# A change to a kernel

A Trainium2 kernel in Tile. Each change is traced through the code before it is run; then its result is given, and at the end why.

## The inputs

From the reference program:

~~~python
D_MODEL = 1024
BATCH = 1
SEQ = 256
DEPTH = 2
HEAD_DIM = 64
A_HEADS = 8
B_HEADS = 4
C_HEADS = 4
A_WIDTH = A_HEADS * HEAD_DIM
B_WIDTH = B_HEADS * HEAD_DIM
C_WIDTH = C_HEADS * HEAD_DIM
MIX_WIDTH = A_WIDTH + B_WIDTH + C_WIDTH
MOBA_BLOCK = 256
MOBA_TOPK = 3
MOBA_QCHUNK = 128
RET_CHUNK = 256
MLSTM_CHUNK = 128
PAD_MULT = 256
CONV_K = 4
RMS_EPS = 1e-6
HEAD_NORM_EPS = 1e-5
ROPE_BASE = 10000.0
SPLIT_SIZES = [A_WIDTH] * 4 + [B_WIDTH] * 4 + [C_WIDTH] * 5 + [C_HEADS, C_HEADS]
N_IN = sum(SPLIT_SIZES)
DEPTH_2 = 1
GRID_W = 64
D_MIX = D_MODEL
N_Q_HEADS = 8
N_KV_HEADS = 2
GQA_GROUP = N_Q_HEADS // N_KV_HEADS
ATTN_W = N_Q_HEADS * HEAD_DIM
KV_W = N_KV_HEADS * HEAD_DIM
LRU_W = D_MIX - ATTN_W
LRU_BLOCKS = 8
LRU_BW = LRU_W // LRU_BLOCKS
LRU_C = 8.0
CONV_W = 4
CONV_PAD_L = 2
ROPE_THETA = 10000.0
ROPE_HALF = HEAD_DIM // 2
Q_BLOCK = 128
N_EXPERTS = 32
TOP_K = 4
D_FF = D_MODEL
SWIGLU_ALPHA = 1.702
SWIGLU_LIMIT = 7.0
MOE_BLOCK = 256
NORM_EPS = 1e-5
def setup_inputs(seed=0):
    out = dict(first_inputs(seed))
    for name, value in second_inputs(seed + 1).items():
        if name != "x":
            out[name + "_2"] = value
    return out
def setup_inputs(seed=0):
    import zlib
    import numpy as np
    out = dict(_drawn_inputs(seed))
    spreads = {}
    factors = {'b_gate_2': 8.0, 'b_up_2': 24.172, 'b_down_2': 8.0}
    for name, (base, spread) in spreads.items():
        noise = np.random.default_rng([zlib.crc32(name.encode()), seed]).standard_normal(out[name].shape)
        drawn = base * np.exp(spread * noise) if base else spread * noise
        out[name] = __import__('jax').numpy.asarray(drawn.astype(out[name].dtype))
    for name, factor in factors.items():
        out[name] = (out[name] * factor).astype(out[name].dtype)
    return out
~~~

## The kernel

This version passes the check below. Parts that the changes do not touch are left out, as marked.

~~~python
from collections import deque
from contextlib import ExitStack
import numpy as np
import concourse.bass as bass
import concourse.tile as tile
from concourse import mybir
F32 = mybir.dt.float32
F32R = mybir.dt.float32r
I32 = mybir.dt.int32
AF = mybir.ActivationFunctionType
OP = mybir.AluOpType
AX = mybir.AxisListType
NEG = -1e30
CAP = 64
LOOK = 3
def _cols(v):
    return np.asarray(v).reshape(-1, 128).T
def _col_layout():
# ... lines 19 to 25 stand in the diff
    return at, off
COLS, NCOLS = _col_layout()
ROWS = {"final": (0, 1024), "final2": (1024, 1024), "gb0": (2048, 8), "gb1": (2056, 8), "qg": (2064, 64),
        "kg": (2128, 64), "br": (2192, 32)}
NROWS = 2224
CST = {}
def _constants():
    f = np.float32
    p = np.arange(128)
    parts = []
    def add(name, a):
        a = np.asarray(a, f).reshape(128, -1)
        CST[name] = (sum(b.shape[1] for b in parts), a.shape[1])
        parts.append(a)
    add("ident", np.eye(128))
    slopes = np.exp2(f(-8.0) * np.arange(1, 9, dtype=f) / f(8)).astype(f)
    def bias(q, k):
# ... lines 43 to 54 left out
    th = (f(1) / (f(10000.0) ** np.linspace(0, 1, 32, dtype=f))).astype(f)
# ... lines 56 to 63 left out
    add("slot", np.tile(np.arange(64), 2)[None, :] + np.zeros((128, 1)))
    add("owner", np.where(p[:, None] // 32 == p[None, :] // 32, p[:, None] % 32, -1))
    return np.ascontiguousarray(np.concatenate(parts, axis=1), dtype=f)
# ... lines 67 to 71 left out
def _prep(i):
# ... lines 73 to 101 left out
    def put(name, v, off=0):
        v = _cols(v)
        c[:, COLS[name][0] + off:COLS[name][0] + off + v.shape[1]] = v
    for l in range(2):
# ... lines 106 to 108 left out
        put(f"cw{l}", a["conv_w"][l])
        put(f"cb{l}", a["conv_b"][l])
    put("n1g", a["norm1_g_2"][0])
    put("final", a["final_norm_w"])
    put("cw2", a["conv_w_2"][0])
    put("cb2", a["conv_b_2"][0])
    put("ba", a["lru_ba_2"][0])
    put("bi", a["lru_bi_2"][0])
    put("lam", a["lru_lam_2"][0])
    put("og", a["attn_out_g_2"][0])
# ... lines 119 to 124 stand in the diff
    z["x"] = np.ascontiguousarray(a["x"].reshape(2, 128, 1024).transpose(1, 0, 2))
    z["const"] = CONST
    return {k: np.ascontiguousarray(v) for k, v in z.items()}
class _Chains:
    def __init__(self):
        self.now, self.chains = 0, []
    def add(self, *steps, after=None):
        if after is not None and after in self.chains:
            after[0].extend(steps)
            return after
        self.chains.append([deque(steps), self.now + steps[0][0]])
        return self.chains[-1]
# ... lines 137 to 142 left out
    def step(self, c):
# ... lines 144 to 148 left out
    def finish(self, c):
        while c in self.chains:
            self.step(c)
# ... lines 152 to 154 left out
def _build(tc, T, out):
    nc = tc.nc
    V, S, G, PE = nc.vector, nc.scalar, nc.gpsimd, nc.tensor
    ctx = ExitStack()
    keep = ctx.enter_context(tc.tile_pool(name="keep", bufs=1))
    small = ctx.enter_context(tc.tile_pool(name="small", bufs=2))
    big = ctx.enter_context(tc.tile_pool(name="big", bufs=1))
    def slot(i, dt=F32):
        return big.tile([128, 2048], dt, name=f"s{i}")
    order, seq = [], []
    def sections(prefix, secs, pairs):
        for n, _, c in secs:
# ... lines 167 to 169 left out
        at = {}
# ... lines 171 to 181 left out
    nsec = len(order)
    for e in range(32):
        order += [(n, (e, h), 512) for n in ("w_gate_2", "w_up_2", "w_down_2") for h in range(4)]
    free, loaded, nxt = deque(), {}, [0]
    def give(*slots):
        free.extend(slots)
        while free and nxt[0] < len(order):
            name, ix, n = order[nxt[0]]
# ... lines 190 to 202 left out
    for hf in range(2):
        nc.sync.dma_start(x[:, hf, :], T["x"][:, hf, :])
    nc.scalar.dma_start(cols, T["cols"])
    ident, before, slots, owner = (cst[:, o:o + 128] for o in range(0, 512, 128))
    give(0, 1, 2, 3)
    one = keep.tile([128, 256], F32, name="one")
    V.memset(one, 1.0)
    rbc = keep.tile([128, 256], F32, name="rbc")
    def col(name, j, n=1):
        return cols[:, COLS[name][0] + j:COLS[name][0] + j + n]
# ... lines 213 to 215 left out
    def load_row(d, name, q=None):
        o, n = ROWS[name]
        (q or nc.scalar).dma_start(d, T["rows"][0:1, o:o + n].to_broadcast([128, n]))
    def sm(name, *shape, dt=F32, bufs=None):
        return small.tile([128, *shape], dt, name=name, bufs=bufs or 2)
    def rsqrt(y, v, n, room=None):
        i, t = room or (sm("rs_i", 20, dt=I32)[:, :n], sm("rs_t", 20)[:, :n])
        V.tensor_scalar(i, v.bitcast(I32), 1, None, op0=OP.arith_shift_right)
        V.tensor_scalar(y.bitcast(I32), i, -1.0, float(0x5F3759DF), op0=OP.mult, op1=OP.add)
        for _ in range(3):
# ... lines 226 to 234 left out
        V.tensor_scalar(s, y, 2.0, None, op0=OP.add)
        V.reciprocal(s, s)
        V.tensor_tensor(s, s, y, op=OP.mult)
        V.tensor_tensor(s2, s, s, op=OP.mult)
# ... lines 239 to 241 left out
        V.scalar_tensor_tensor(p, p, 1.0, s, op0=OP.add, op1=OP.mult)
        V.tensor_scalar(p, p, 2.0, None, op0=OP.mult)
# ... lines 244 to 251 left out
    mid = p1.enter_context(tc.tile_pool(name="mid", bufs=2))
    def bank(tag, bufs=1):
        return ps.tile([128, 512], F32, name=tag, bufs=bufs)
# ... lines 255 to 260 left out
    def two(t):
        return t.rearrange("p (a b) -> p a b", a=2)
    def heads(t):
        return t.rearrange("p (h d) -> p h d", d=64)
    todo = _Chains()
    chunks, done, pos = deque(), {}, [0]
    def split_chunk():
# ... lines 268 to 280 left out
        (V if el == "V" else G).tensor_tensor(lo, w, h.bitcast(F32), op=OP.subtract)
        chunks.append((h, lo))
        done[i] = done.get(i, 0) + 1
        if done[i] == 2:
            release(i)
        pos[0] += 1
    def next_chunk():
# ... lines 288 to 297 stand in the diff
            h, lo = next_chunk()
            for k in range(2):
                kt = 2 * c + k
# ... lines 301 to 303 left out
                todo.turn()
        return t
    def sec_feat(a, s=None):
        t = [pj(s), pj(s)]
        for c in range(4):
            h, lo = next_chunk()
            for k in range(2):
# ... lines 311 to 314 left out
                    mm3(d, h[:, k, f], lo[:, k, f], a[0][:, kt, :], a[1][:, kt, :], kt == 0 and fb % 2 == 0, kt == 7)
                todo.turn()
        return [two(v) for v in t]
# ... lines 318 to 325 stand in the diff
        for i in range(2):
# ... lines 327 to 333 stand in the diff
        for kt in range(8):
            last[0] = PE.transpose(t[kt // 2][:, kt % 2, 128 * hf:128 * hf + 128], x[:, hf, 128 * kt:128 * kt + 128], ident)
        return t
    def x_stats(eps, junk, bc=True, on_act=False):
        ss, r, rh = sm("ss", 2), sm("rr", 2), sm("rh", 2)
        for hf in range(2):
            sum_sq(ss[:, hf:hf + 1], x[:, hf, :], junk[:, hf, :], hf or on_act)
        rstd(r, ss, 2, 1024, eps)
        V.tensor_scalar(rh, r, 0.5, None, op0=OP.mult)
# ... lines 343 to 345 left out
    def spread(r):
        def step():
            t = bank("tr")
# ... lines 349 to 355 stand in the diff
            if j == 2:
                todo.flush()
            for c in range(2):
                h, lo = next_chunk()
                for k in range(2):
                    for hf in range(2):
                        q = slice(128 * hf, 128 * hf + 128)
                        mm3(t[c][hf], yT[0][:, p + k, q], yT[1][:, p + k, q], h[:, k, :], lo[:, k, :], j + k == 0, False)
                    todo.turn()
        todo.flush()
        p, w = pairs[-1], [next_chunk(), next_chunk()]
        for hf in range(2):
# ... lines 368 to 372 left out
        for hf in range(2):
# ... lines 374 to 377 left out
        t = mid.tile([128, 512], F32, name="th")[:, :src.shape[-1]]
        S.activation(t, src, AF.Tanh, scale=0.5)
        V.scalar_tensor_tensor(dst, t, 1.0, src, op0=OP.add, op1=OP.mult)
    def gate2(dst, src, r):
        t = mid.tile([128, 512], F32, name="t2")[:, :src.shape[-1]]
        S.activation(t, src, AF.Copy, scale=r)
        silu2(dst, t)
    def head_norm(y, gate, dst):
        v, g = (u.rearrange("p a (h d) -> p (a h) d", d=64) for u in (y, gate))
        st = {}
        def centre():
            s1 = sm("hn1", 8)
            V.tensor_reduce(s1, v, axis=AX.X, op=OP.add)
            V.tensor_scalar(s1, s1, 1.0 / 64, None, op0=OP.mult)
            V.tensor_tensor(v, v, s1[:, :, None].to_broadcast([128, 8, 64]), op=OP.subtract)
            st["sq"] = mid.tile([128, 512], F32, name="t2")
            S.activation(st["sq"], y.rearrange("p a b -> p (a b)"), AF.Square)
        def scale():
            s2, r = sm("hn2", 8), sm("hn3", 8)
            V.tensor_reduce(s2, heads(st["sq"]), axis=AX.X, op=OP.add)
            rstd(r, s2, 8, 64, 1e-5)
            G.tensor_tensor(g, g, r[:, :, None].to_broadcast([128, 8, 64]), op=OP.mult)
        def gated():
            V.scalar_tensor_tensor(dst, y, 0.5, gate, op0=OP.mult, op1=OP.mult)
        return [(1, centre), (2, scale), (3, gated)]
    s21, s22, s23 = slot(21), slot(22), slot(23)
    decay, mask = s23[:, 0:1536].rearrange("p (h q) -> p h q", h=4), s23[:, 1536:1792]
# ... lines 405 to 419 left out
    def hybrid(l, xt):
        hT, yT = parts(8), parts(10)
        for kt in range(8):
# ... lines 423 to 425 left out
        ysrc = lambda kt, hf: y[:, hf, 128 * kt:128 * kt + 128]
        ygain = lambda kt: col(f"y{l}", kt - 4)
        four = lambda v: v.rearrange("p (a b) -> p a b", a=4)
        t13, t14, t15, t16, t17, t18 = (slot(i) for i in range(13, 19))
        cx, cz = four(t13[:, 0:1024]), four(t13[:, 1024:2048])
        rt, bT = two(t13[:, 0:1024]), four(t13[:, 1024:2048])
        cqk = four(t14[:, 0:1024])
# ... lines 433 to 436 left out
        co, bv, gB = two(t16[:, 0:512]), two(t16[:, 1024:1536]), two(t16[:, 1536:2048])
        wx, gC = t17[:, 0:1536].rearrange("p (h q) -> p h q", h=4), two(t17[:, 1536:2048])
        pp, hc = t18[:, 0:1536].rearrange("p (h q) -> p h q", h=4), two(t18[:, 1536:2048])
        hb = two(t14[:, 1024:1536])
        cv = s22[:, 1152:1672].rearrange("p (a h d) -> p a h d", a=2, h=4)
        st = {}
        def scores_T(pp, kT, qT, factor, w, k0):
            c0, n = (256, 128) if k0 else (0, 256)
            t = [sc(), sc()]
            for i in range(2):
                for b in range(2):
                    p = slice(64 * b, 64 * b + 64)
                    PE.matmul(t[b][:, n * i:n * i + n], kT[p, i, k0:k0 + 128], qT[p, i, k0:256], start=True, stop=True)
            for b in range(2):
                V.scalar_tensor_tensor(pp[:, b::2, c0:c0 + n], two(t[b][:, :2 * n]), factor, w[:, b::2, c0:c0 + n],
                                       op0=OP.mult, op1=OP.mult)
        def mix(pp, d, h, hf, v):
            PE.matmul(d, pp[:, h, 128 * hf:128 * hf + 128], v(0, h), start=True, stop=hf == 0)
            if hf:
# ... lines 456 to 462 stand in the diff
        def conv_act(i):
            silu2(t14[:, 512 * i:512 * i + 512], t13[:, 1024 + 512 * i:1536 + 512 * i])
        def gates1():
            f = st["gz"][:, :, 4:8]
            a, m = (sm(f"ga{k}", 2, 4) for k in range(2))
            V.scalar_tensor_tensor(a, f, -1.0, f, op0=OP.mult, op1=OP.max)
            S.activation(a, a, AF.Exp, scale=-1.0)
# ... lines 470 to 472 left out
        def gates2():
# ... lines 474 to 486 left out
        def gates3():
# ... lines 488 to 495 left out
        def gates4(i):
            t = two(sc())
            uc = st["uc"]
            for j in range(2):
                h = 2 * i + j
                PE.matmul(t[:, j, :], ident[0:4, h:h + 1].to_broadcast([4, 128]), st["sm"][:, 2, :], start=True, stop=True)
            for j in range(2):
                h = 2 * i + j
                V.scalar_tensor_tensor(wx[:, h, 0:256], t[:, j, :], uc[:, h:h + 1], mask, op0=OP.subtract, op1=OP.add)
                V.scalar_tensor_tensor(wx[:, h, 256:384], t[:, j, 128:256], uc[:, 4 + h:5 + h], mask[:, 0:128],
                                       op0=OP.subtract, op1=OP.add)
            S.activation(wx[:, 2 * i:2 * i + 2, :], wx[:, 2 * i:2 * i + 2, :], AF.Exp, scale=-1.0)
# ... lines 508 to 523 left out
        def b_mix():
# ... lines 525 to 573 left out
        for hf in range(2):
# ... lines 575 to 577 left out
        t = sec_feat(hT)
        rb = rbc[:, None, :].to_broadcast([128, 2, 256])
        for i in range(2):
            V.tensor_tensor(cx[:, 2 * i:2 * i + 2, :], t[i], rb, op=OP.mult)
        c_conv = todo.add(*[(1, lambda b=b: conv(b)) for b in range(2)], (1, lambda: conv_act(0)),
                          *[(1, lambda b=b: conv(b)) for b in range(2, 4)], (1, lambda: conv_act(1)))
        t = sec_tok(hT, 264)
        gz = sm("gz", 2, 8)
        st["gz"] = gz
# ... lines 587 to 596 stand in the diff
            s, o = heads(t[hf]), heads(rt[:, hf, :])
            cs = rcos[:, None, 64 * hf:64 * hf + 64].to_broadcast([128, 8, 64])
            sn = rsin[:, None, 64 * hf:64 * hf + 64]
            r1 = mid.tile([128, 512], F32, name="t2")
            V.scalar_tensor_tensor(o, s, r[:, hf:hf + 1], cs, op0=OP.mult, op1=OP.mult)
            for a, b in ((0, 32), (32, 0)):
# ... lines 603 to 611 stand in the diff
        for hf in range(2):
            S.activation(bv[:, hf, :], t[hf][:, 0:256], AF.Copy, scale=r[:, hf:hf + 1])
            gate2(gB[:, hf, :], t[hf][:, 256:512], r[:, hf:hf + 1])
# ... lines 615 to 621 stand in the diff
        t = sec_feat(hT)
        for i in range(2):
            V.tensor_tensor(ak[:, 2 * i:2 * i + 2, :], t[i], rb, op=OP.mult)
        todo.finish(c_b)
        todo.add((1, lambda: a_scores(0, 0)), (2, lambda: a_scores(0, 1)), (2, lambda: a_trans(0, 0, 0)), (1, lambda: a_scores(1, 0)),
                 (1, lambda: a_trans(0, 1, 0)), (2, lambda: a_scores(1, 1)), (1, lambda: a_trans(1, 0, 0)),
                 (1, lambda: a_trans(1, 0, 1)), (1, lambda: a_trans(1, 1, 0)), (1, lambda: a_trans(1, 1, 1)))
        t = sec_tok(hT)
        for hf in range(2):
# ... lines 631 to 633 left out
        for hf in range(2):
# ... lines 635 to 637 left out
    def mixer(xt):
        hT, yT = parts(8), parts(10)
        gain = sm("gain", 8, bufs=1)
        V.tensor_tensor(gain, col("n1g", 0, 8), col("final", 0, 8), op=OP.mult)
        for kt in range(8):
# ... lines 643 to 646 left out
        flat = lambda v: v.rearrange("p a b -> p (a b)")
        t13, t14, t15, t16, t17, t18, t21, t22, t23 = (slot(i) for i in (13, 14, 15, 16, 17, 18, 21, 22, 23))
        cx, xc = four(t13[:, 0:1024]), four(t13[:, 1024:2048])
# ... lines 650 to 653 left out
        hs = [four(t16[:, 1024:2048]), four(t18[:, 0:1024])]
# ... lines 655 to 663 left out
        lam, hb = sm("lam", 3, 8, bufs=1), sm("hb", 2, 8, bufs=1)
# ... lines 665 to 669 left out
        V.tensor_tensor(m4, m4, p, op=OP.add)
        V.tensor_scalar(m4, m4, 4.0, None, op0=OP.mult)
        V.tensor_scalar(lam[:, 2, :], m4, -1.0, None, op0=OP.mult)
        V.tensor_scalar(hb[:, 0, :], col("ba", 0, 8), 0.5, None, op0=OP.mult)
        V.tensor_scalar(hb[:, 1, :], col("bi", 0, 8), 0.5, None, op0=OP.mult)
# ... lines 675 to 685 left out
            V.tensor_scalar(xc[:, b, :], cx[:, b, :], w(2), col("cb2", b), op0=OP.mult, op1=OP.add)
# ... lines 687 to 698 left out
        def scan_in(d):
            a, i, tt, q = flat(la[d]), flat(li[d]), flat(lt[d]), flat(hs[d])
            V.scalar_tensor_tensor(i, i, 1.0, flat(xc), op0=OP.add, op1=OP.mult)
            G.tensor_tensor(q, a, a, op=OP.mult)
            V.scalar_tensor_tensor(tt, q, 1.0, tt, op0=OP.add, op1=OP.mult)
            S.activation(tt, tt, AF.Sqrt, scale=0.25)
            (V if d else G).tensor_tensor(i, i, tt, op=OP.mult)
        def scan(d):
            for b in range(4):
                o = slice(None, None, -1) if d else slice(None)
                V.tensor_tensor_scan(hs[d][:, b, o], la[d][:, b, o], li[d][:, b, o], 0.0, OP.mult, OP.add)
# ... lines 710 to 717 stand in the diff
                for j, h0, n in ((0, 0, 8), (1, 8, 2)):
                    h = slice(h0, h0 + n)
                    V.tensor_tensor(heads(s1[:, hf, :])[:, h, :], v[:, hf, h, :], ct[:, j, hf, :][:, None, :].to_broadcast([128, n, 64]),
# ... lines 721 to 723 left out
                    for b in range(2):
                        V.tensor_tensor(o4[:, :, :, b, :], v4[:, :, :, 1 - b, :], s4[:, None, :, b, :].to_broadcast([128, n, 2, 16]),
                                        op=OP.mult)
                V.tensor_tensor(qk[:, hf, :], s1[:, hf, :], o[:, hf, :], op=OP.add)
            rstd(flat(qn), flat(ss), 20, 64, 1e-6)
            for hf in range(2):
                k = v[:, hf, 8:10, :]
# ... lines 731 to 736 stand in the diff
                    PE.transpose(t[:, o:o + 128], qk[:, hf, 128 * b:128 * b + 128], ident)
            n = len(blocks)
            S.activation(aT[:, blocks[0]:blocks[0] + n, :], t[:, :256 * n].rearrange("p (a b) -> p a b", b=256), AF.Copy,
                         scale=0.125 if blocks[0] < 4 else 1.0)
        def scores(hf, g):
            pr = mid.tile([128, 4, 256], F32, name="apr")
            mx, su = sm("amx", 4), sm("asum", 4, bufs=4)
            st["pr", hf, g], st["sum", hf, g] = pr, su
            for b in range(2):
# ... lines 746 to 751 left out
                for i in range(2):
                    j = 2 * i + b
                    S.activation(pr[:, j, :], t[:, 256 * i:256 * i + 256], AF.Exp, bias=mx[:, j:j + 1],
                                 scale=qn[:, hf, 4 * g + j:4 * g + j + 1], accum_out=su[:, j:j + 1])
# ... lines 756 to 778 left out
        def out_norm(c):
            ss, q = sm("oss", 2), sm(f"orr{c}", 2, bufs=1)
# ... lines 781 to 785 left out
        ysrc = lambda kt, hf: y[:, hf, 128 * kt:128 * kt + 128]
        og = lambda kt: col("og", kt)
# ... lines 788 to 801 left out
        def s_lg():
            t = sec_tok(hT, s="a")
            for hf in range(2):
                g = gl[:, hf, :]
                u, z = (mid.tile([128, 512], F32, name=n) for n in ("t2", "th"))
                S.activation(z, t[hf], AF.Copy, scale=r[:, hf:hf + 1])
                S.activation(u, z, AF.Square)
                V.tensor_scalar(u, u, 0.044715, 1.0, op0=OP.mult, op1=OP.add)
                G.tensor_tensor(u, z, u, op=OP.mult)
                S.activation(u, u, AF.Tanh, scale=0.7978845608028654)
                V.scalar_tensor_tensor(g, u, 1.0, z, op0=OP.add, op1=OP.mult)
# ... lines 813 to 819 stand in the diff
        s_q()
        s_kv()
        s_lx()
# ... lines 823 to 825 left out
        for hf, order in ((0, ((0, 0), (0, 1), (1, 0), (1, 1))), (1, ((0, 0), (1, 0), (1, 1), (0, 1)))):
# ... lines 827 to 843 left out
        scan_in(1)
        scan(1)
        lru_add()
# ... lines 847 to 853 stand in the diff
        for c in (PAIRS2[0] // 4, PAIRS2[2] // 4):
            t = [[pj(), pj()] for _ in range(2)]
            for p in (4 * c, 4 * c + 2):
# ... lines 857 to 869 left out
    def two_norms():
        u, fg, junk = two(slot(12)), slot(23)[:, 0:1024], slot(23)[:, 1024:2048]
        load_row(fg, "final")
        ss, v, q = (sm(n, 4, bufs=1) for n in ("ss4", "v4", "r4"))
        for hf in range(2):
# ... lines 875 to 881 left out
        for hf in range(2):
# ... lines 883 to 885 left out
    def busy(ins, n, t):
        with tc.issue_after(ins.ins) if ins else ExitStack():
            for _ in range(n):
                PE.matmul(t[:, 0:128], one[:, 0:128], one[:, 0:128], start=True, stop=True)
    for l in range(2):
        if not l:
            busy(None, 6, bank("pjb", 2))
        t = x_T(0)
        x_T(1, t)
        if not l:
            busy(last[0], 8, bank("pjb", 2))
        hybrid(l, t)
    t = x_T(0)
    x_T(1, t)
    mixer(t)
# ... lines 901 to 918 stand in the diff
    for t in (M1, M2):
        V.memset(t, 0.0)
    eps = ew.tile([128, 1], F32, name="eps")
    V.memset(eps, 1e-5)
    nc.scalar.dma_start(rbc, T["b_down"])
    def router():
        xT = t23.rearrange("p (k t) -> p k t", k=8)
        wr, br = t22[:, 1024:1280], t22[:, 1280:1312]
        lg, mr = (t22[:, o:o + 72].rearrange("p (a b) -> p a b", a=2) for o in (1312, 1384))
        mask, m8, sel, nv = (t22[:, o:o + n].rearrange("p (a b) -> p a b", a=2)
# ... lines 929 to 935 stand in the diff
        x_T(1, [two(t) for t in tt])
        for kt in range(8):
            t = two(tt[kt // 2])[:, kt % 2, :]
            if kt % 2:
                V.tensor_scalar(xT[:, kt, :], t, col("n2g", kt), None, op0=OP.mult)
            else:
                S.activation(xT[:, kt, :], t, AF.Copy, scale=col("n2g", kt))
        for hf in range(2):
            V.tensor_scalar(xh[:, hf, :], x[:, hf, :], r[:, hf:hf + 1], None, op0=OP.mult)
        t = G1
        for hf in range(2):
            for kt in range(8):
                ins = PE.matmul(t[:, 32 * hf:32 * hf + 32], xT[:, kt, 128 * hf:128 * hf + 128], wr.rearrange("p (k e) -> p k e", k=8)[:, kt, :],
# ... lines 949 to 953 left out
        for hf in range(2):
# ... lines 955 to 958 left out
            V.tensor_tensor(mask[:, hf, :], mr[:, hf, 0:32], lg[:, hf, 0:32], op=OP.not_equal)
            V.tensor_scalar(nv[:, hf, 0:1], m8[:, hf, 0:1], -1.0, None, op0=OP.mult)
            S.activation(gates[:, hf, :], lg[:, hf, 0:32], AF.Exp, bias=nv[:, hf, 0:1])
            V.scalar_tensor_tensor(gates[:, hf, :], gates[:, hf, :], 1.0, mask[:, hf, :], op0=OP.mult, op1=OP.mult,
                                   accum_out=nv[:, hf, 1:2])
            V.reciprocal(nv[:, hf, 1:2], nv[:, hf, 1:2])
            V.tensor_scalar(gates[:, hf, :], gates[:, hf, :], nv[:, hf, 1:2], None, op0=OP.mult)
        t = U1
        PE.matmul(t[:, 0:32], before, mask[:, 0, :], start=True, stop=True)
# ... lines 968 to 983 stand in the diff
        hi = ew.tile([128, 2, 64], F32R, name="hj")[:, :, 0:32]
        V.memset(d[:, 0:2, 32:64], 0.0)
        V.tensor_copy(d[:, 0:2, 0:32], rank)
        V.tensor_copy(hi, gates)
        V.tensor_copy(d[:, 2:4, 0:32], hi.bitcast(F32))
        V.tensor_tensor(d[:, 2:4, 32:64], gates, hi.bitcast(F32), op=OP.subtract)
        for k in range(4):
            PE.transpose(t[0:64, 128 * k:128 * k + 128], d[:, k, :], ident)
        V.tensor_copy(rg, t[0:64, :])
        for k in (0, 32):
            V.tensor_copy(sel[k:k + 32, :], ident[k:k + 32, k:k + 32])
    total = [[bank(f"a{hf}{c}") for c in range(2)] for hf in range(2)]
    def last_bias(h):
        if not h:
            gx = ew.tile([128, 256], F32, name="backm").rearrange("p (a q) -> p a q", a=2)
            V.tensor_copy(gx.rearrange("p a (q e) -> p a q e", q=4), gates[:, :, None, :].to_broadcast([128, 2, 4, 32]))
            for hf in range(2):
                PE.transpose(M1[:, 128 * hf:128 * hf + 128], gx[:, hf, :], ident)
            V.tensor_copy(one, M1[:, 0:256])
        for q in (h, h + 2):
            p = slice(32 * q, 32 * q + 32)
# ... lines 1005 to 1052 stand in the diff
        v = V.scalar_tensor_tensor(h, th, 1.0, h, op0=OP.add, op1=OP.mult)
        V.tensor_scalar(th, tt[1], 7.0, -7.0, op0=OP.min, op1=OP.max)
        V.scalar_tensor_tensor(h, th, 1.0, h, op0=OP.add, op1=OP.mult)
        if label:
# ... lines 1057 to 1077 stand in the diff
        return v, a
    def scatter(back, yp, stop=False):
        for hf in range(2):
            for k in range(2):
                for c in range(2):
                    p = slice(64 * c, 64 * c + 64)
                    last[0] = PE.matmul(total[hf][c], back[p, 128 * hf:128 * hf + 128], yp[k][p, :], start=False, stop=stop and k == 1,
                              skip_group_check=True)
# ... lines 1086 to 1176 stand in the diff
            d, o = x[:, hf, 512 * c:512 * c + 512], ss[:, 2 * hf + c:2 * hf + c + 1]
            V.tensor_tensor(d, d, total[hf][c], op=OP.add)
            S.activation(junk, d, AF.Square, accum_out=o)
    for hf in range(2):
        r, i, q = (a[:, hf:hf + 1] for a in (rr, ri, rt))
        for c in range(2):
            V.scalar_tensor_tensor(v[:, hf:hf + 1], ss[:, 2 * hf + c:2 * hf + c + 1], 1.0 / 1024, v[:, hf:hf + 1] if c else eps,
                                   op0=OP.mult, op1=OP.add)
        rsqrt(r, v[:, hf:hf + 1], 1, (i.bitcast(I32), q))
# ... lines 1186 to 1202 left out
~~~

## The check

Each version is built for the chip and then run in the instruction-level simulator with its race detector on. The run must end, and the outputs must be finite and agree with the reference within bounds. A version can fail by a data race, a semaphore race, a deadlock, NaN or inf, wrong values, a read of memory that it has not written, or a refusal by the build. The simulator fills memory that was never written with NaN and refuses most reads of bytes that still belong to an earlier tile. Tile gives a tile its slot at its first write; tiles of one tag take their slots in the order in which the code first writes them, while other ready work may be reordered; a deadlock over slots is found when the kernel is built.

## Change 1, to the kernel above

~~~diff
--- before.py
+++ after.py
@@ -19,7 +19,7 @@
     at, off = {}, 0
     for name, n in (
         ("norm0", 8), ("norm1", 8), ("y0", 4), ("y1", 4), ("cw0", 16), ("cw1", 16), ("cb0", 4), ("cb1", 4),
-        ("slotp", 1), ("n1g", 8), ("final", 8), ("cw2", 16), ("cb2", 4), ("ba", 8), ("bi", 8), ("lam", 8), ("og", 8), ("n2g", 8),
+        ("slotp", 1), ("upper", 1), ("n1g", 8), ("final", 8), ("cw2", 16), ("cb2", 4), ("ba", 8), ("bi", 8), ("lam", 8), ("og", 8), ("n2g", 8),
     ):
         at[name] = (off, n)
         off += n
@@ -119,6 +119,7 @@
     put("og", a["lru_out_g_2"][0], 4)
     put("n2g", a["norm2_g_2"][0])
     put("slotp", np.arange(128) % 64)
+    put("upper", np.arange(128) % 64 // 32)
     z["cols"] = c
     z["rows"] = np.concatenate([a["final_norm_w"], a["final_g_2"], a["gate_bias"][0], a["gate_bias"][1],
                                 a["q_norm_g_2"][0], a["k_norm_g_2"][0], a["b_router_2"][0]])[None, :]
@@ -288,10 +289,11 @@
         while len(chunks) < LOOK and pos[0] < len(seq):
             split_chunk()
         return chunks.popleft()
+    last = [None]
     def mm3(d, ah, al, bh, bl, start, stop):
         PE.matmul(d, ah, bh, start=start, stop=False, skip_group_check=True)
         PE.matmul(d, ah, bl, start=False, stop=False, skip_group_check=True)
-        PE.matmul(d, al, bh, start=False, stop=stop, skip_group_check=True)
+        last[0] = PE.matmul(d, al, bh, start=False, stop=stop, skip_group_check=True)
     def sec_tok(a, n=512, s=None):
         t = [pj(s), pj(s)]
         for c in range(4):
@@ -318,8 +320,11 @@
     def split_T(t, dst, kt, g):
         S.activation(dst[0][:, kt, :], t, AF.Copy, scale=g)
         V.scalar_tensor_tensor(dst[1][:, kt, :], t, g, dst[0][:, kt, :].bitcast(F32), op0=OP.mult, op1=OP.subtract)
-    def to_T(src, dst, kt, gain):
-        t = two(bank("tr"))
+    def to_T(src, dst, kt, gain, n=0):
+        t = bank("tr")
+        if n:
+            busy(last[0], n, t)
+        t = two(t)
         for i in range(2):
             for hf in range(2):
                 PE.transpose(t[:, i, 128 * hf:128 * hf + 128], src(kt + i, hf), ident)
@@ -327,7 +332,6 @@
             split_T(t[:, i, :], dst, kt + i, gain(kt + i) if gain else 1.0)
     def parts(i):
         return [slot(i + k, F32R).rearrange("p (k t) -> p k t", k=8) for k in range(2)]
-    last = [None]
     def x_T(hf, t=None):
         if t is None:
             t = [two(bank("tr")), two(bank("pv")), two(sc()), two(sc())]
@@ -349,7 +353,7 @@
             for hf in range(2):
                 PE.matmul(t[:, 128 * hf:128 * hf + 128], r[:, hf:hf + 1].to_broadcast([128, 128]), ident, start=True, stop=True)
             S.activation(rbc, t[:, 0:256], AF.Copy)
-        todo.add((3, step))
+        todo.add((6, step))
     def out_proj(yT, pairs):
         t = [[pj(), pj()] for _ in range(2)]
         for j, p in enumerate(pairs[:-1]):
@@ -456,7 +460,7 @@
                 PE.matmul(d, pp[:, h, 256:384], v(1, h), start=False, stop=True)
         def conv(b):
             w = lambda j: col(f"cw{l}", 4 * j + b)
-            V.tensor_scalar(cz[:, b, :], cx[:, b, :], w(3), col(f"cb{l}", b), op0=OP.mult, op1=OP.add)
+            S.activation(cz[:, b, :], cx[:, b, :], AF.Identity, scale=w(3), bias=col(f"cb{l}", b))
             for j in range(3):
                 d = cz[:, b, 3 - j:256]
                 V.scalar_tensor_tensor(d, cx[:, b, 0:253 + j], w(j), d, op0=OP.mult, op1=OP.add)
@@ -587,10 +591,10 @@
         for hf in range(2):
             V.scalar_tensor_tensor(gz[:, hf, :], t[hf][:, 256:264], r[:, hf:hf + 1], gbs[:, l, :], op0=OP.mult, op1=OP.add)
             gate2(gC[:, hf, :], t[hf][:, 0:256], r[:, hf:hf + 1])
-        c_gates = todo.add((1, gates1), (3, gates2), (3, gates3), (1, lambda: gates4(0)), (1, lambda: gates4(1)))
+        c_gates = todo.add((1, gates1), (6, gates2), (3, gates3), (1, lambda: gates4(0)), (1, lambda: gates4(1)))
         def c_last():
             todo.add((1, lambda: c_mix(0)), (1, lambda: c_mix(1)), *head_norm(hc, gC, y[:, :, 768:1024]),
-                     (1, lambda: to_T(ysrc, yT, 6, ygain)))
+                     (3, lambda: to_T(ysrc, yT, 6, ygain)))
         t = sec_tok(hT)
         todo.finish(c_conv)
         for hf in range(2):
@@ -603,9 +607,8 @@
                 V.scalar_tensor_tensor(heads(r1)[:, :, a:a + 32], s[:, :, b:b + 32], r[:, hf:hf + 1],
                                        sn[:, :, a:a + 32].to_broadcast([128, 8, 32]), op0=OP.mult, op1=OP.mult)
             G.tensor_tensor(rt[:, hf, :], rt[:, hf, :], r1, op=OP.add)
-        todo.finish(c_gates)
         c_sc = todo.add((1, lambda: scores_T(pp, cqk[:, 2:4, :], cqk[:, 0:2, :], 1.0 / 32, wx, 0)),
-                        (2, lambda: scores_T(pp, cqk[:, 2:4, :], cqk[:, 0:2, :], 1.0 / 32, wx, 128)))
+                        (2, lambda: scores_T(pp, cqk[:, 2:4, :], cqk[:, 0:2, :], 1.0 / 32, wx, 128)), after=c_gates)
         todo.add((2, c_last), after=c_sc)
         st["b_T"] = todo.add((3, lambda: b_T(0)), (1, lambda: b_T(1)))
         t = sec_tok(hT)
@@ -615,7 +618,8 @@
         todo.finish(c_sc)
         c_b = todo.add((1, lambda: scores_T(wx, bT[:, 2:4, :], bT[:, 0:2, :], 1.0, decay, 0)),
                        (2, lambda: scores_T(wx, bT[:, 2:4, :], bT[:, 0:2, :], 1.0, decay, 128)),
-                       (2, b_mix), *head_norm(hb, gB, y[:, :, 512:768]), (1, lambda: to_T(ysrc, yT, 4, ygain)))
+                       (2, b_mix), *head_norm(hb, gB, y[:, :, 512:768]),
+                       (0, lambda: todo.add((3, lambda: to_T(ysrc, yT, 4, ygain)))))
         t = sec_feat(hT)
         for i in range(2):
             V.scalar_tensor_tensor(aq[:, 2 * i:2 * i + 2, :], t[i], 0.125, rb, op0=OP.mult, op1=OP.mult)
@@ -710,8 +714,9 @@
         qn = sm("qn", 2, 10, bufs=1)
         def rope():
             v, (s1, o) = qk.rearrange("p a (h d) -> p a h d", d=64), (two(u[:, 0:1280]) for u in (flat(y), t14))
-            ss, sq = sm("qs", 2, 10, bufs=1), t14[:, 1280:1920]
-            for hf in range(2):
+            ss = sm("qs", 2, 10, bufs=1)
+            for hf in range(2):
+                sq = (t14, flat(y))[hf][:, 1280:1920]
                 S.activation(sq, qk[:, hf, :], AF.Square)
                 V.tensor_reduce(ss[:, hf, :], heads(sq), axis=AX.X, op=OP.add)
             for hf in range(2):
@@ -731,6 +736,8 @@
                 V.tensor_tensor(k, k, qn[:, hf, 8:10, None].to_broadcast([128, 2, 64]), op=OP.mult)
         def rope_T(blocks):
             t = bank("tr")
+            if not blocks[0]:
+                busy(last[0], 9, t)
             for i, b in enumerate(blocks):
                 for hf in range(2):
                     o = 256 * i + 128 * hf
@@ -813,7 +820,7 @@
         def lru_out(hf):
             t = bank("pv")
             for b in range(4):
-                PE.transpose(t[:, 128 * b:128 * b + 128], hs[0][:, b, 128 * hf:128 * hf + 128], ident)
+                last[0] = PE.transpose(t[:, 128 * b:128 * b + 128], hs[0][:, b, 128 * hf:128 * hf + 128], ident)
             V.scalar_tensor_tensor(y[:, hf, 512:1024], t, 0.5, gl[:, hf, :], op0=OP.mult, op1=OP.mult)
         def lru_add():
             V.tensor_tensor(flat(hs[0]), flat(hs[0]), flat(hs[1]), op=OP.add)
@@ -847,7 +854,7 @@
         lru_out(0)
         lru_out(1)
         out_norm(1)
-        to_T(ysrc, yT, 4, og)
+        to_T(ysrc, yT, 4, og, 16)
         to_T(ysrc, yT, 6, og)
         give(8, 9)
         give(13, 14, 15, 16, 17, 18, 21)
@@ -901,18 +908,15 @@
     p1.close()
     ps = ctx.enter_context(tc.tile_pool(name="pm", bufs=1, space=bass.MemoryType.PSUM))
     ew = ctx.enter_context(tc.tile_pool(name="ew", bufs=1))
-    bias = ew.tile([128, 2, 512], F32R, name="bias")
+    bias = ew.tile([128, 512], F32, name="bias")
     gates, rank = (sm(n, 2, 32, bufs=1) for n in ("gates", "rank"))
     count = small.tile([1, 32], I32, name="count", bufs=1)
+    most, place = ew.tile([1, 1], I32, name="most"), ew.tile([128, 32], F32, name="place")
     t22, t23 = slot(22), slot(23)
     xh = slot(12).rearrange("p (a b) -> p a b", a=2)
     def yw(dt):
         t = ew.tile([128, 1024], dt, name="yw")
         return t[:, 0:512], t[:, 512:1024]
-    raw = ew.tile([128, 1024], F32, name="yw")[:, 0:512]
-    def split_bias():
-        S.activation(bias[:, 0], raw, AF.Copy)
-        V.tensor_tensor(bias[:, 1], raw, bias[:, 0].bitcast(F32), op=OP.subtract)
     G1, U1, M1, M2 = (bank(n) for n in ("g", "u", "m1", "m2"))
     for t in (G1, U1):
         V.memset(t[:, 256:512], 0.0)
@@ -929,7 +933,7 @@
                              for o, n in ((1456, 64), (1520, 16), (1536, 16), (1552, 4)))
         nc.scalar.dma_start(wr, T["w_router"])
         load_row(br, "br")
-        nc.scalar.dma_start(raw, T["bias"])
+        nc.scalar.dma_start(bias, T["bias"])
         r, _ = x_stats(1e-5, xh, False, True)
         tt = [bank(n) for n in ("a00", "a01", "a10", "a11")]
         x_T(0, [two(t) for t in tt])
@@ -968,16 +972,18 @@
         PE.matmul(t[:, 32:64], one[:, 0:128], mask[:, 0, :], start=True, stop=False)
         PE.matmul(t[:, 32:64], before, mask[:, 1, :], start=False, stop=True)
         for hf in range(2):
-            ins = PE.matmul(t[0:1, 64:96], one[:, 0:1], mask[:, hf, :], start=hf == 0, stop=hf == 1)
+            ins = PE.matmul(t[:, 64:96], one[:, 0:128], mask[:, hf, :], start=hf == 0, stop=hf == 1)
         busy(ins, 4, M2)
         V.scalar_tensor_tensor(rank, mask, -1000.0, t[:, 0:64].rearrange("p (a b) -> p a b", a=2), op0=OP.mult, op1=OP.add)
         V.tensor_scalar(rank, rank, 1000.0, None, op0=OP.add)
         V.tensor_copy(count, t[0:1, 64:96])
+        V.tensor_scalar(place, t[:, 64:96], 32.5, -32.0, op0=OP.is_lt, op1=OP.mult)
+        V.tensor_scalar(place, place, col("upper", 0), col("slotp", 0), op0=OP.mult, op1=OP.add)
+        V.tensor_reduce(most, t[0:1, 64:96], axis=AX.X, op=OP.max)
     router()
     gain = cols[:, COLS["n2g"][0]:COLS["n2g"][0] + 8]
-    xTs = [t22[:, o:o + 1024].rearrange("p (k n) -> p k n", k=8) for o in (0, 1024)]
+    xTs = [t22[:, o:o + 512].rearrange("p (k n) -> p k n", k=8) for o in (0, 512)]
     hid, th, hT, hm1 = (t23[:, o:o + 512] for o in range(0, 2048, 512))
-    hot = ew.tile([128, 2, 2, 64], F32, name="hot")
     rg, sel = ew.tile([64, 512], F32R, name="rg"), ew.tile([64, 32], F32R, name="sel")
     def rank_rows():
         t, d = M2, ew.tile([128, 4, 64], F32, name="backm")
@@ -1005,48 +1011,42 @@
             for hf in range(2):
                 PE.matmul(total[hf][q // 2][:, 256 * h:256 * h + 256], one[p, 128 * hf:128 * hf + 128], rbc[p, :], start=False, stop=False,
                           skip_group_check=True)
-    def one_hots(b):
-        for hf in range(2):
-            V.tensor_tensor(hot[:, hf], rank[:, hf, 2 * b:2 * b + 2, None].to_broadcast([128, 2, 64]),
-                            slots[:, None, 0:64].to_broadcast([128, 2, 64]), op=OP.is_equal)
     def places(e, j, at=None):
         t, m = M2, "m" if j > 1 else ""
         g, back = at or (ew.tile([128, 1], F32, name="g" + m, bufs=2), ew.tile([128, 256], F32R, name="back" + m, bufs=1 if j else 2))
         PE.matmul(t, sel[:, e:e + 1].to_broadcast([64, 128]), rg, start=True, stop=True)
-        V.tensor_scalar(back, t[:, 0:256], -64.0 * j, col("slotp", 0), op0=OP.add, op1=OP.is_equal)
+        V.tensor_scalar(back, t[:, 0:256], -64.0 * j, col("slotp", 0) if j else place[:, e:e + 1], op0=OP.add, op1=OP.is_equal)
         V.tensor_tensor_reduce(t[:, 256:512], back.bitcast(F32), t[:, 256:512], 1.0, 0.0, OP.mult, OP.add, g)
         return g, back
-    def pick(b, q):
-        t = M1.rearrange("p (k n) -> p k n", k=4)
-        for i in range(4):
-            kt = 4 * q + i
-            for hf in range(2):
-                last[0] = PE.matmul(t[:, i, :], xh[:, hf, 128 * kt:128 * kt + 128], hot[:, hf].rearrange("p e s -> p (e s)"), start=hf == 0, stop=hf == 1)
-        V.tensor_tensor(xTs[b % 2][:, 4 * q:4 * q + 4, :], t, gain[:, 4 * q:4 * q + 4, None].to_broadcast([128, 4, 128]), op=OP.mult)
-    def pick_more(e, j, xT):
-        r, hj = sm("rj", 2), ew.tile([128, 2, 64], F32, name="hj")
-        V.tensor_scalar(r, rank[:, :, e], -64.0 * j, None, op0=OP.add)
+    def pick(e, j, xT):
+        r, hj = rank[:, :, e], ew.tile([128, 2, 64], F32, name="hot", bufs=2)
+        if j:
+            r = sm("rj", 2)
+            V.tensor_scalar(r, rank[:, :, e], -64.0 * j, None, op0=OP.add)
         for hf in range(2):
             V.tensor_scalar(hj[:, hf, :], slots[:, 0:64], r[:, hf:hf + 1], None, op0=OP.is_equal)
         t = M1.rearrange("p (k n) -> p k n", k=8)
         for kt in range(8):
             for hf in range(2):
-                PE.matmul(t[:, kt, :], xh[:, hf, 128 * kt:128 * kt + 128], hj[:, hf, :], start=hf == 0, stop=hf == 1)
-        xT = xT.rearrange("p (k n) -> p k n", k=8)
+                last[0] = PE.matmul(t[:, kt, :], xh[:, hf, 128 * kt:128 * kt + 128], hj[:, hf, :], start=hf == 0, stop=hf == 1)
         V.tensor_tensor(xT, t, gain[:, :, None].to_broadcast([128, 8, 64]), op=OP.mult)
         return xT
-    def product(t, own, xT, w, m, j, label=None, hint="LikelyTaken"):
-        d = t[:, 256 * j:256 * j + 256]
+    def few(t, own, xT, w, m):
+        d = t[:, 0:256]
         for kt in range(8):
-            if kt == 6:
-                for k in range(2):
-                    PE.matmul(d, own, bias[:, k, 256 * m:256 * m + 256], start=False, stop=False, skip_group_check=True)
             for q in range(4):
                 o = 1024 * (kt % 2) + 256 * q
-                last[0] = PE.matmul(d[32 * q:32 * q + 32, :], xT(kt, j), w[4 * m + kt // 2][:, o:o + 256], start=kt == 0, stop=kt == 7,
+                last[0] = PE.matmul(d[32 * q:32 * q + 32, :], xT[:, kt, 0:32], w[4 * m + kt // 2][:, o:o + 256], start=kt == 0, stop=False,
                                     skip_group_check=True)
-                if label and not kt and not q:
-                    foresee(label, last[0], PEE, hint)
+        PE.matmul(d, own[:, 0], bias[:, 256 * m:256 * m + 256], start=False, stop=True, skip_group_check=True)
+    def many(t, own, xT, w, m):
+        for kt in range(8):
+            for c in range(2):
+                o = 1024 * (kt % 2) + 512 * c
+                last[0] = PE.matmul(t[64 * c:64 * c + 64, :], xT[:, kt, :], w[4 * m + kt // 2][:, o:o + 512], start=kt == 0, stop=False,
+                                    skip_group_check=True)
+        for k in range(2):
+            PE.matmul(t[:, 256 * k:256 * k + 256], own[:, 1 + k], bias[:, 256 * m:256 * m + 256], start=False, stop=k == 1, skip_group_check=True)
     def gated(tt, h, label=None):
         V.tensor_scalar(h, tt[0], 7.0, None, op0=OP.min)
         a = S.activation(th, h, AF.Tanh, scale=0.851)
@@ -1057,21 +1057,23 @@
             foresee(label, v, mybir.EngineType.DVE)
             foresee(label, a, mybir.EngineType.Activation)
     def turned(h, d, t):
-        d = d.rearrange("p (j b q t) -> p j b q t", j=2, b=2, q=4)
         for c in range(4):
             PE.transpose(t[:, 128 * c:128 * c + 128], h[:, 128 * c:128 * c + 128], ident)
-        S.activation(d[:, 0], t[:, 0:256], AF.Copy, scale=0.5)
-        V.tensor_scalar(d[:, 1], t[:, 256:512], 0.5, None, op0=OP.mult)
-        return d
-    def down(a, w, t):
+        S.activation(d[:, 0:256], t[:, 0:256], AF.Copy, scale=0.5)
+        V.tensor_scalar(d[:, 256:512], t[:, 256:512], 0.5, None, op0=OP.mult)
+    def few_down(d, w, t):
+        for q in range(4):
+            for b in range(2):
+                for c in range(2):
+                    o = 64 * c + 32 * b
+                    last[0] = PE.matmul(t[o:o + 32, :], d[:, 128 * b + 32 * q:128 * b + 32 * q + 32],
+                                        w[8 + q][:, 1024 * b + 512 * c:1024 * b + 512 * c + 512], start=q == 0, stop=q == 3, skip_group_check=True)
+    def many_down(d, w, t):
         for kt in range(8):
-            q, b = divmod(kt, 2)
             for c in range(2):
-                for j in range(2):
-                    o = 64 * c + 32 * j
-                    PE.matmul(t[o:o + 32, :], a[:, j, b, q, :], w[8 + q][:, 1024 * b + 512 * c:1024 * b + 512 * c + 512],
-                              start=kt == 0, stop=kt == 7, skip_group_check=True)
-        return t
+                o = 128 * (kt % 4) + 64 * (kt // 4)
+                last[0] = PE.matmul(t[64 * c:64 * c + 64, :], d[:, o:o + 64], w[8 + kt // 2][:, 1024 * (kt % 2) + 512 * c:1024 * (kt % 2) + 512 * c + 512],
+                                    start=kt == 0, stop=kt == 7, skip_group_check=True)
     def weighted(yp, t, g):
         a = S.activation(yp[0], t, AF.Copy, scale=g)
         v = V.scalar_tensor_tensor(yp[1], t, g, yp[0].bitcast(F32), op0=OP.mult, op1=OP.subtract)
@@ -1086,91 +1088,93 @@
     def foresee(label, ins, engine, hint="LikelyTaken"):
         with tc.issue_after(ins.ins):
             tc.mark_branch_hint_location(label, hint=hint, engines=[engine])
-    def rest(e, own, w, n, j):
-        xT, hm = yw(F32)
-        xT = pick_more(e, j, xT)
-        hm = hm if j > 1 else hm1
-        f = lambda kt, k: xT[:, kt, 32 * k:32 * k + 32]
+    def rest(e, own, w, j, hm):
+        xT = pick(e, j, yw(F32)[0].rearrange("p (k n) -> p k n", k=8))
         for m in range(2):
-            product((M1, M2)[m], own, f, w, m, 0)
-        with tc.If(n > CAP * j + 32):
-            for m in range(2):
-                product((M1, M2)[m], own, f, w, m, 1)
+            many((M1, M2)[m], own, xT, w, m)
         gated((M1, M2), hm)
-        if j > 1:
-            g, back = places(e, j)
-            a = turned(hm, th, M1)
-            t = down(a, w, M2)
-            yp = yw(F32R)
-            weighted(yp, t, g)
-            scatter(back, yp)
-        if j < 3:
-            with tc.If(n > CAP * (j + 1)):
-                rest(e, own, w, n, j + 1)
-    one_hots(0)
+    hot_T = lambda e: pick(e, 0, xTs[e % 2])
     rank_rows()
     none = ew.tile([128, 256], F32R, name="backm")[0:1, 0:128]
     V.tensor_scalar(none, ident[0:1, :], 0.0, None, op0=OP.mult)
-    for q in range(2):
-        pick(0, q)
-    split_bias()
-    fr = t22[:, 0:1024]
+    hot_T(0)
+    fr = t22[:, 1024:2048]
+    load_row(fr, "final2")
     PEE = mybir.EngineType.PE
     def new_own(e):
-        own = ew.tile([128, 128], F32R, name="own", bufs=2)
-        V.tensor_scalar(own, owner, float(e), None, op0=OP.is_equal)
+        own = ew.tile([128, 3, 128], F32, name="own", bufs=2)
+        V.tensor_scalar(own[:, 0], owner, float(e), None, op0=OP.is_equal)
+        v = owner.rearrange("p (c k t) -> p c k t", c=2, k=2)
+        for k in range(2):
+            V.tensor_scalar(own[:, 1 + k].rearrange("p (c h t) -> p c h t", c=2, h=2), v[:, :, k, None, :].to_broadcast([128, 2, 2, 32]), float(e), None,
+                            op0=OP.is_equal)
         return own
     own = new_own(0)
     for e in range(32):
         i0 = nsec + 12 * e
         w = [loaded[i0 + k][0] for k in range(12)]
-        b, i = divmod(e, 2)
         n = nc.values_load(count[0:1, e:e + 1], min_val=0, max_val=256, skip_runtime_bounds_check_because="a count of 256 tokens")
-        if not i and b < 15:
-            one_hots(b + 1)
-        if e == 30:
-            load_row(fr, "final2")
-        xT = xTs[b % 2][:, :, 64 * i:64 * i + 64]
-        f = lambda kt, k: xT[:, kt, 32 * k:32 * k + 32]
-        product(G1, own, f, w, 0, 0, f"one{e}", n > 32)
+        xT = xTs[e % 2]
+        if not e:
+            for hf in range(2):
+                for c in range(2):
+                    PE.matmul(total[hf][c], none, rg[0:1, :], start=True, stop=False, skip_group_check=True)
+        np = nc.values_load(count[0:1, e:e + 1], engines=[PEE], min_val=0, max_val=256, skip_runtime_bounds_check_because="a count of 256 tokens")
+        with tc.If(np <= 32, label=f"few{e}") as some:
+            for m in range(2):
+                few((G1, U1)[m], own, xT, w, m)
+        with some.Else():
+            for m in range(2):
+                many((G1, U1)[m], own, xT, w, m)
         if e:
             scatter(back, yp)
-        else:
-            for hf in range(2):
-                for c in range(2):
-                    PE.matmul(total[hf][c], none, rg[0:1, :], start=True, stop=False, skip_group_check=True)
         if e in (3, 5):
             last_bias(e // 4)
         g, back = places(e, 0)
-        product(U1, own, f, w, 1, 0)
-        with tc.If(n > 32, label=f"one{e}"):
-            product(G1, own, f, w, 0, 1, f"more{e}")
-            product(U1, own, f, w, 1, 1)
-            with tc.If(n > CAP, label=f"more{e}"):
-                rest(e, own, w, n, 1)
+        with tc.If(n > CAP, label=f"more{e}"):
+            rest(e, own, w, 1, hm1)
         for k in range(8):
             release(i0 + k)
         gated((G1, U1), hid, f"down{e}")
-        if b < 15:
-            pick(b + 1, i)
-            foresee(f"down{e}", last[0], PEE)
-        a = turned(hid, hT, G1)
+        if e < 31:
+            hot_T(e + 1)
+        turned(hid, hT, G1)
         if e < 31:
             next_own = new_own(e + 1)
-        t = down(a, w, U1)
+        with tc.If(np <= 32) as some:
+            few_down(hT, w, U1)
+        with some.Else():
+            many_down(hT, w, U1)
         yp = yw(F32R)
-        v, s = weighted(yp, t, g)
-        foresee(f"one{e + 1}", v, mybir.EngineType.DVE) if e < 31 else None
+        weighted(yp, U1, g)
         with tc.If(n > CAP, label=f"down{e}"):
             scatter(back, yp)
             places(e, 1, (g, back))
-            a = turned(hm1, th, M1)
-            t = down(a, w, M2)
-            weighted(yp, t, g)
+            turned(hm1, th, M1)
+            many_down(th, w, M2)
+            weighted(yp, M2, g)
         for k in range(8, 12):
             release(i0 + k)
         own = next_own
+    n = nc.values_load(most[0:1, 0:1], min_val=0, max_val=256, skip_runtime_bounds_check_because="a count of 256 tokens")
     scatter(back, yp, True)
+    with tc.If(n > 2 * CAP, label="many"):
+        room = list(free)[:12]
+        for e in range(32):
+            n = nc.values_load(count[0:1, e:e + 1], min_val=0, max_val=256, skip_runtime_bounds_check_because="a count of 256 tokens")
+            with tc.If(n > 2 * CAP):
+                w = [slot(i) for i in room]
+                for k, (name, ix, _) in enumerate(order[nsec + 12 * e:nsec + 12 * e + 12]):
+                    nc.sync.dma_start(w[k], T[name][ix])
+                own = new_own(e)
+                for j in (2, 3):
+                    rest(e, own, w, j, hid)
+                    g, back = places(e, j)
+                    turned(hid, hT, M1)
+                    many_down(hT, w, M2)
+                    yp = yw(F32R)
+                    weighted(yp, M2, g)
+                    scatter(back, yp, True)
     junk, ss, v, rr, ri, rt = t23[:, 0:512], *(t23[:, o:o + 4] for o in range(512, 532, 4))
     for hf in range(2):
         for c in range(2):
~~~

### Trace

1. Hunks in order.
 - Columns: one-wide `upper`, filled with `(p%64)//32`.
 - `last` moves above `mm3`, which now sets it.
 - `to_T` gains `n` filler matmuls in bank `tr`. `spread` waits 6 turns.
 - `conv`: the first pass into `cz` moves to ScalarE.
 - `gates2` waits 6; `finish(c_gates)` goes and `c_sc` is chained `after=c_gates`. Two `to_T` steps wait 3.
 - `rope`: `sq` for hf 1 moves to `flat(y)[:,1280:1920]`. `rope_T` gains fillers. `lru_out` sets `last`.
 - Experts: `bias` becomes F32 [128,512]; new `most`, `place`; `xTs` halves; `hot` becomes a rotating tag; `own` becomes [128,3,128]. `few`/`many` and `few_down`/`many_down` sit behind PE-only Ifs on `np`.
 - Ranks above 128 go to a final `many` block that reloads weights.

2. Fillers. Is `last[0]` None in `to_T`, `rope_T` or the mixer? `sec_*` runs `mm3` first, and `lru_out` assigns its transpose. `busy` writes `t[:,0:128]` with start and stop, then fp32 transposes overwrite it in the same tile on the same engine. The edge points to an earlier PE instruction, so no cycle forms.

3. Spread. A `sec_feat` makes 4 chunks times 2 `turn()` = 8 turns. A step due at 6 is traced before `cx` is multiplied by `rb`. `turn` itself is left out; by the counts, 6 is below 8.

4. Conv. `scale*in+bias` equals `cx*w(3)+cb`, with both operands [128,1] SBUF columns. The Trainium skill (ScalarE: Activation LUTs) gives exactly this form and says scale and bias may be per-partition pointers. Each following DVE pass reads `d` in `cz`, a RAW that is tracked.

5. Chains. Gates take 1+6+3+1+1 = 12 turns, then scores 1+2 and `c_last` 2. If `c_gates` is alive, `add` extends it and returns it, so `gates4` still writes `wx` before the scores read it. If it has ended, a fresh chain starts. `finish(c_sc)` still stands before `c_b`, whose scores overwrite `wx`. After `c_last`, the steps take 1+1+1+2+3+3 = 11 turns against 16 in the next two `sec_feat`. The b-side `to_T` is due 3 turns after `finish(c_b)` at the latest, with 8 turns to come in the next `sec_tok` alone. Both are traced before `out_proj`.

6. Rope. hf 0 squares into `t14[1280:1920]`, hf 1 into `flat(y)[1280:1920]`. `s1` takes y columns 0:1280 and `o` takes t14 0:1280, so no overlap among these. Another tenant of y's tail would be in left-out lines; the printed writers of y (`lru_out` and the attention output) come later. Nothing printed contradicts the move.

7. Router. `t[:,64:96]` in U1 now has M=128; start at hf 0 and stop at hf 1, after the earlier groups are complete. Every partition holds the counts. `place` = -32 or 0, times `upper`, plus `slotp`: two fp32 pointers. Count 20, p=40: 40-32 = 8. Count 33: 40. `most` is the maximum of row 0, written to I32 before its load after the loop.

8. `few`, e=0, count 20. G1 rows 32q..32q+31, columns 0:256, start at kt 0 in each quadrant. The bias matmul covers four quadrants with start False. The Trainium skill (PSUM — Partial Sum Buffer) says bits are set per quadrant and column, so it adds on all of them. `own[:,0]` picks row 32q+e, which is quarter q. Columns 256:512 hold the memset zero on trip 0 and finite old values later; `gated` clips and the down step ignores them.

9. `few_down`: chunk b, columns 32q hold features 256q+128b+p, paired with `w[8+q]` at 1024b: K tile 2q+b. Output 64c+32b+token is a partial sum for b. Is half lost? `place` makes rows token and 32+token match the same rank, with the same `g`, and `scatter` sums over the 64 rows. Both halves add. All four quadrants of U1 are written.

10. `many`, middle trip e=15, count 40. Rows 64c, 512 columns, one bank. `own[:,1+k]` at (c,h,t) reads the owner of quarter 2c+k, whose features are 512c+256k, and adds at columns 256k. Transposed chunk i at 64c is K tile 4c+i; `many_down` reads 128*(kt%4)+64*(kt//4), the same place. `place` is `slotp` there.

11. Buffers. `hot_T(e+1)` writes `xTs[(e+1)%2]`, last read at e-1. `fr` in t22[1024:2048] replaces `wr`, `mask` and `lg`, all read earlier in the router; the WAR is tracked. One `yw` slot: `scatter` reads the old yp before `rest` allocates. `none` on `backm` is read at e=0, before `gx` at e=3. `hm1` survives from `more` to `down`.

12. Control. Bodies under `np` contain PE instructions only, matching `engines=[PEE]`. `Else` follows directly. `n` on all engines guards the mixed blocks. Hints use `v` and `a` outside Ifs. The local name `np` hides numpy throughout `_build`; no printed line of it uses numpy.

13. The `many` block. At e=31 `order` is exhausted, so `free` gathers at least 12 slots; the reloads come after their last readers. For j=2,3: `rest` fills hid, `places` uses M2, `turned` M1, then `many_down` M2. At count 150, j=3 matches nothing: `back` and `g` are zero and add zero. Accumulating after a stop still adds, since no start clears the total banks.

14. Space. Bytes per partition: bias -2048, own +2048, hot 1024 to 1024, place +128, most and one column +8 before padding. The total cannot be formed, as the x, const and mid allocations are left out; the growth is under 300 bytes.

15. Weighing: layouts, bits, tag order and chain order all close. The riskiest new access is the split down product, closed by `place[:, e:e + 1]` and the `upper` column. The residue is y's unseen tail, the unseen space total and builder treatment of PE-only Ifs. The forecast is a pass.

Verdict before the run: it passes the check (chance of passing: 77 in 100).

### Result

The version passed the check.

## Why change 1 passed

A near version deadlocked:

~~~text
DeadlockException: Deadlock detected!
Tile yw_16339 (needed by I-16361, InstTensorTensor from kernel.py::1036) is waiting for a slot of tag 'yw' (without tag= or offset=, a tile's tag is its name) of pool 'ew' (bufs=1); all of that tag's slots are held by yw_16250.
If the tiles on a line above must be live at the same time, raise bufs= for their tag or give some of them another tag.
  line 1210, in kernel: with tile.TileContext(nc) as tc:
~~~

From that version to this one (the hunks that bear on the fault; 6 others are left out):

~~~diff
--- before.py
+++ after.py
@@ -1164,6 +1158,6 @@
         own = next_own
     n = nc.values_load(most[0:1, 0:1], min_val=0, max_val=256, skip_runtime_bounds_check_because="a count of 256 tokens")
+    scatter(back, yp, True)
     with tc.If(n > 2 * CAP, label="many"):
-        scatter(back, yp)
         room = list(free)[:12]
         for e in range(32):
@@ -1176,11 +1170,10 @@
                 for j in (2, 3):
                     rest(e, own, w, j, hid)
+                    g, back = places(e, j)
                     turned(hid, hT, M1)
                     many_down(hT, w, M2)
-                    places(e, j, (g, back))
+                    yp = yw(F32R)
                     weighted(yp, M2, g)
-                    scatter(back, yp)
-        V.tensor_scalar(back, back.bitcast(F32), 0.0, None, op0=OP.mult)
-    scatter(back, yp, True)
+                    scatter(back, yp, True)
     junk, ss, v, rr, ri, rt = t23[:, 0:512], *(t23[:, o:o + 4] for o in range(512, 532, 4))
     for hf in range(2):
~~~

The easiest place to break was the closing block for experts above `2 * CAP`, because `yw` has one slot. Its first pass calls `rest(e, own, w, j, hid)`, where `pick` fills `yw(F32)[0]`. By then `scatter(back, yp, True)`, now placed before `with tc.If(n > 2 * CAP, label="many"):`, has made the last read of the loop's `yp`. Each pass then takes `yp = yw(F32R)` after `many` has read the picked tile, and scatters it before the next `pick`.

The near version named no new `yp` there. It ran `weighted(yp, M2, g)` on the tile from before the block, and `scatter(back, yp, True)` read that tile after it. The old tile therefore had to live across `rest`, whose `pick` needs the same slot. The message fits: an `InstTensorTensor` needs `yw_16339`, which is likely `pick`'s gain multiply, while `yw_16250`, likely the old `yp`, holds the only slot. The rule is in the message: all of the tag's slots are held.

The half-sized down products hold by code: with `place`, rows t and 32+t match one rank, and `scatter` sums both.

On a chip. No chip run of this version is shown, and a pass in the simulator leaves that open.

The trace in hindsight. The forecast was right. Steps 8 to 10 closed the arithmetic of the split. Step 11 closed the slot order only inside the expert loop: "`scatter` reads the old yp before `rest` allocates". Step 13 followed the final block's banks but never its `yw` tiles, where the near version deadlocked, so that risk was left untested.

Step 1 is false in "Ranks above 128": j=2 subtracts 128 and slot 0 matches rank 128, so the block takes ranks from 128 upward.

Step 6 is false in calling the attention output a printed writer of y: in the mixer, after `rope`, only `lru_out`'s write is printed.

Steps 3, 6, 13 and 14 leaned on left-out lines: `turn`, y's other tenants, `release` and the space total. The result settles the build doubts on space and PE-only Ifs, and shows no fault in y's tail. Whether the check's inputs ever enter the `many` block is not run as far as printed.

To carry over. When a block that allocates from a one-slot tag is added after a loop, check that the tile carried out of the loop has its last read before the block, and that each pass takes its own tile after the previous one's last reader.
